# A change to a kernel

A Trainium2 kernel in raw Bass. Each change is traced through the code before it is run; then its result is given, and at the end why.

## The inputs

From the reference program:

~~~python
D_MODEL = 1024
BATCH = 1
SEQ = 512
DEPTH = 2
GRID_W = 64
CTX_LEN = 256
EPS = 1e-6
CONV_K = 3
DN_HEADS = 4
DN_DK = 128
DN_DV = 128
DN_DIRS = 2
DN_CHUNK = 64
ATT_HEADS = 8
ATT_KV_HEADS = 2
ATT_HD = 64
ATT_GROUPS = ATT_HEADS // ATT_KV_HEADS
Q_BLOCK = 128
ROPE_THETA = 10000.0
ROPE_AXIS_DIM = ATT_HD // 2
SC_DIM = D_MODEL
D_FF = 2816
N_EVEN = (DEPTH + 1) // 2
N_ODD = DEPTH // 2
DN_K_W = DN_HEADS * DN_DK
DN_V_W = DN_HEADS * DN_DV
DN_SCAL_W = DN_DIRS * DN_HEADS
ATT_Q_W = ATT_HEADS * ATT_HD
ATT_KV_W = ATT_KV_HEADS * ATT_HD
OFF_DN_K = 0
OFF_DN_V = OFF_DN_K + DN_K_W
OFF_DN_ALPHA = OFF_DN_V + DN_V_W
OFF_DN_BETA = OFF_DN_ALPHA + DN_SCAL_W
OFF_ATT_K = OFF_DN_BETA + DN_SCAL_W
OFF_ATT_V = OFF_ATT_K + ATT_KV_W
KV_COLS = OFF_ATT_V + ATT_KV_W
QO_DN_Q = 0
QO_DN_G = QO_DN_Q + DN_K_W
QO_ATT_Q = QO_DN_G + DN_V_W
Q_COLS = QO_ATT_Q + ATT_Q_W
PROJ_COLS = KV_COLS + Q_COLS
MIX_W = DN_V_W + ATT_Q_W
kernel_name = 'hybrid_deltanet_gqa_shortconv_dit_trunk'
~~~

The reference program's inputs, by name, type and shape:

~~~text
x: float32 [1, 512, 1024]
c: float32 [1, 1024]
ctx: float32 [1, 256, 1024]
c_ctx: float32 [1024]
mod_w: float32 [2, 1024, 6144]
mod_b: float32 [2, 6144]
norm_mix_pre: float32 [2, 1024]
norm_mix_post: float32 [2, 1024]
norm_ffn_pre: float32 [2, 1024]
norm_ffn_post: float32 [2, 1024]
hyb_w_in: float32 [1, 1024, 2832]
hyb_w_out: float32 [1, 1024, 1024]
dn_conv_w: float32 [1, 3, 1536]
dn_a_log: float32 [1, 2, 4]
dn_dt_bias: float32 [1, 2, 4]
dn_out_norm: float32 [1, 128]
att_q_norm: float32 [1, 64]
att_k_norm: float32 [1, 64]
sc_w_in: float32 [1, 1024, 3072]
sc_conv_w: float32 [1, 3, 1024]
sc_w_out: float32 [1, 1024, 1024]
ffn_w_up: float32 [2, 1024, 5632]
ffn_conv_w: float32 [2, 3, 2816]
ffn_w_down: float32 [2, 2816, 1024]
~~~

## The kernel

This version passes the check below. Parts that the changes do not touch are left out, as marked.

~~~python
import numpy as np
from contextlib import ExitStack
import concourse.bass as bass
from concourse import mybir
F32 = mybir.dt.float32
F32R = mybir.dt.float32r
ALU = mybir.AluOpType
ACT = mybir.ActivationFunctionType
AX = mybir.AxisListType
P = 128
D_MODEL, SEQ, CTX = 1024, 512, 256
ALL = CTX + SEQ
EPS = 1e-6
KC = D_MODEL // P
# ... lines 15 to 18 left out
A_HEADS, A_KV, HD = 8, 2, 64
GRID_W, ROPE_THETA = 64, 10000.0
NT = ALL // P
NTC = CTX // P
NL = NT - NTC
LEVELS = 7
CHUNK_ORDER = [[0, 1, 2, 3, 4, 5], [1, 0, 5, 4, 3, 2]]
MODS = 6 * KC
C_ID, C_ONE, C_TRI, C_STRICT, C_LVL, C_BLK = 0, 1, 2, 4, 6, 6 + 2 * LEVELS
NCONST = C_BLK + 1
V_MIXPRE, V_MIXPOST, V_FFNPRE, V_FFNPOST = 0, 16, 32, 48
V_C, V_CCTX, V_DNOUT, V_QN, V_KN, V_SCCONV = 64, 72, 80, 81, 82, 83
V_ROWS = [V_SCCONV + 24, 96, 36, 66, 66]
O_ALPHA, O_AK = 1024, 1040
O_Q, O_G, O_AQ = 1296, 1808, 2320
UW = 256
# ... lines 35 to 40 left out
def hybrid_trunk(nc, A, out):
    ctx = ExitStack()
    with ctx:
        base = [(nc.sbuf_base + 31) // 32 * 32]
        end = nc.sbuf_usable_end
        def place(name, cols, dt=F32, at=None):
            off = base[0] if at is None else at
            t = nc.alloc_sbuf_tensor_at(name, [P, cols], dt, offset=off)
            if at is None:
                base[0] += (cols * 4 + 31) // 32 * 32
            assert off + cols * 4 <= end, (name, off + cols * 4, end)
            return t
        def view(tile, pat, **k):
            return tile[:, :].rearrange(pat, **k)
        const = view(place("const", NCONST * P), "p (k n) -> p k n", n=P)
        x = view(place("x", KC * SEQ), "p (c t) -> p c t", t=SEQ)
        vec = view(place("vec", 5 * P), "p (k n) -> p k n", n=P)
        modv = view(place("modv", 2 * MODS * 2), "p (l m w) -> p l m w", l=2, w=2)
        cvec = view(place("cvec", KC * 2), "p (k w) -> p k w", w=2)
        pre_w = view(place("pre_w", 5 * KC), "p (k c) -> p k c", c=KC)
        post_w = view(place("post_w", 4 * KC), "p (k c) -> p k c", c=KC)
        eps = place("eps", 1)
        odev = place("head_dev", HEADS * NL)
        dev = place("norm_dev", 9 * NL)
        ring_at = base[0]
        raw = [place(f"w_raw{i}", KC * UW) for i in range(2)]
        whi = [place(f"w_hi{i}", KC * UW, F32R) for i in range(2)]
        wlo = [place(f"w_lo{i}", KC * UW, F32R) for i in range(2)]
        tmp_at = base[0]
        tmp = [place(f"tmp{i}", SEQ) for i in range(4)]
        R = base[0]
        K = 1024
        def region(name, cols, at, dt=F32):
            return place(name, cols, dt, R + int(at * K))
        h_hi = view(region("h_hi", KC * SEQ, 88, F32R), "p (c t) -> p c t", t=SEQ)
        h_lo = view(region("h_lo", KC * SEQ, 104, F32R), "p (c t) -> p c t", t=SEQ)
        qy, qz, qx = ([region(f"sum_{n}{i}", SEQ, 104 + 4 * k + 2 * i) for i in range(2)] for k, n in enumerate("yzx"))
        acc_y, acc_z = (region(f"sum_acc_{n}", SEQ, 116 + 2 * k) for k, n in enumerate("yz"))
        xT = view(region("xT", NL * D_MODEL, 104), "p (n c) -> p n c", c=D_MODEL)
        zT = x[:, :, :].rearrange("p c t -> p (c t)").rearrange("p (n c) -> p n c", c=D_MODEL)
        y = view(region("y", KC * SEQ, 88), "p (c t) -> p c t", t=SEQ)
        mid_hi = view(region("mid_hi", FC * SEQ, 0, F32R), "p (c t) -> p c t", t=SEQ)
        mid_lo = view(region("mid_lo", FC * SEQ, 44, F32R), "p (c t) -> p c t", t=SEQ)
        mix_hi = view(region("mix_hi", KC * SEQ, 0, F32R), "p (c t) -> p c t", t=SEQ)
        mix_lo = view(region("mix_lo", KC * SEQ, 16, F32R), "p (c t) -> p c t", t=SEQ)
        cv = view(region("cv", KC * SEQ, 32), "p (c t) -> p c t", t=SEQ)
        xin = view(region("xin", NL * D_MODEL, 0), "p (n c) -> p n c", c=D_MODEL)
# ... lines 88 to 96 stand in the diff
        hc_lo = view(region("hc_lo", KC * CTX, 65, F32R), "p (c t) -> p c t", t=CTX)
        xc = view(region("xc", KC * CTX, 73), "p (c t) -> p c t", t=CTX)
        kT = view(region("kT", HEADS * ALL, 0), "p (h t) -> p h t", t=ALL)
        qT = view(region("qT", HEADS * SEQ, 12), "p (h t) -> p h t", t=SEQ)
        vT = view(region("vT", HEADS * ALL, 20), "p (h t) -> p h t", t=ALL)
        gT = view(region("gT", HEADS * SEQ, 32), "p (h t) -> p h t", t=SEQ)
        aq = view(region("aq", HEADS * SEQ, 40), "p (h t) -> p h t", t=SEQ)
        ak = region("ak", ALL, 48)
        av = region("av", ALL, 51)
        ab = region("ab", ALL, 54)
        nsm = region("item_dev", 96, 57)
        sqt = [region(f"sqt{i}", ALL, 63 + 3 * i) for i in range(2)]
        cosT = region("cosT", SEQ, 58)
        sinT = region("sinT", SEQ, 60)
        oT = view(region("oT", HEADS * SEQ, 57), "p (h t) -> p h t", t=SEQ)
        S = [view(region(f"S{d}", HEADS * P, 65 + 2 * d), "p (h t) -> p h t", t=P) for d in range(2)]
        smallv = view(region("dn_small", 8 * NT * 8, 69), "p (k n c) -> p k n c", k=8, c=8)
        abt = view(region("abt", NT * 16, 70.5), "p (n c) -> p n c", c=16)
        alog = region("alog", 16, 87)
        DT = []
        spots = [88 + 2 * i for i in range(12)], [112, 114, 116, 118] + [71 + 2 * i for i in range(8)]
        for d in range(2):
            t, free = {}, list(spots[d])
            for n in ("tu", "zs", "bl", "ta", "tb", "qg", "kbvn", "bv", "kd", "nw"):
                a0 = free.pop(0)
# ... lines 122 to 125 left out
                v = region(f"dn_{n}{d}", w, a0)
                t[n] = view(v, "p (h t) -> p h t", t=P)
            DT.append(t)
        PTh = [view(region(f"PTh{i}", NT * SEQ, a0, F32R), "p (n t) -> p n t", t=SEQ) for i, a0 in enumerate((88, 57))]
        PTl = [view(region(f"PTl{i}", NT * SEQ, a0, F32R), "p (n t) -> p n t", t=SEQ) for i, a0 in enumerate((100, 69))]
        prob = [region(f"prob{i}", ALL, a0) for i, a0 in enumerate((81, 84, 54))]
# ... lines 132 to 135 left out
        def bank(b, n=512, o=0):
            return PS[:, b * 512 + o:b * 512 + o + n]
        sems = {}
        def sem(name):
            if name not in sems:
                sems[name] = ctx.enter_context(nc.semaphore(name))
            return sems[name]
        def rep(eng, n, body, peel=0):
            for i in range(peel):
                body(i)
            if n - peel > 1:
                with eng.Fori(peel, n) as i:
                    body(i)
            elif n > peel:
                body(peel)
        def cnt(value):
            return max(value, 0) if isinstance(value, int) else value
        PAIRS = MODS - 8
        DN_PAIRS = 24
        def acc_c(j):
            return 3 * (j + 1)
        def landed(j):
            return 16 * (j // MSLOTS + 1)
        def z_count(s, l, d):
            return (s * (LEVELS - 1) + l - 1) * 2 + d + 1
        def u_count(s, l, d):
            return (s * (LEVELS - 1) + l) * 2 + d + 1
        MOD_LEVEL = [LEVELS * (j // 4) + 2 * (j % 4) for j in range(DN_PAIRS)]
        def mod_block(i, lag):
# ... lines 165 to 170 stand in the diff
            if isinstance(u, int):
                return sum(16 * (3 if 12 <= v < 16 else 4 if v in (10, 11) else 1) for v in range(s, u + 1, 2))
            return 8 * (u - s) + 16 + 112
        C = lambda k, n=1: const[:, k:k + n, :].rearrange("p k n -> p (k n)")
        ident, ones = C(C_ID), C(C_ONE)
        rv = [view(t, "p (k n) -> p k n", n=UW) for t in raw]
        wh = [view(t, "p (k n) -> p k n", n=UW) for t in whi]
        wl = [view(t, "p (k n) -> p k n", n=UW) for t in wlo]
        f32 = lambda a: a.bitcast(F32)
        R1C, R2C, SXX, SU, SV = (dev[:, 2 * NL + NL * i:3 * NL + NL * i] for i in range(5))
        ACC, TURNED = KC - 1, len(TURN_AT)
        def yz_adds(j, t):
            return 2 * (ACC - 1) * j + (2 if j < 3 else 1) * t
        def xz_count(j, t):
            return (KC + ACC - 1) * j + t + 1 + min(max(t - 1, 0), ACC - 1)
        def out_base(j):
            return (0, 4, 4, 0)[j]
        def up_base(f, par):
            return 4 * ((par + f) % 2)
        def spare(j):
# ... lines 191 to 193 left out
        def norm_sums(j, q):
            return bank(sum_bank(j, q), NL, NL * q)
        def bc(a, n):
            return a.unsqueeze(2).to_broadcast([a.shape[0], a.shape[1], n])
        def bh(a, n):
            return a.unsqueeze(1).to_broadcast([a.shape[0], n, a.shape[1]])
# ... lines 200 to 205 left out
        def hyb_bank(u, stream, r):
            return bank(4 + u % 2, CTX, r * CTX) if stream == "ctx" else bank(LAT_BANK[u, r])
        def conv_jobs(u):
            if u < 4 or u in (6, 7):
                kind, first = (kT, 0) if u < 2 else (vT, 4) if u < 4 else (qT, 8)
                for stream in ("ctx", "lat") if u < 4 else ("lat",):
                    for r in range(2):
                        hd = 2 * (u % 2) + r
                        cols = slice(0, SEQ) if u > 4 else slice(0, CTX) if stream == "ctx" else slice(CTX, ALL)
# ... lines 215 to 218 left out
        ITEM_BANK = (6, 4, 5)
        ITEMS_IN = {6: (0,), 7: (1, 2), 8: (3,), 9: (4, 5), 10: (6, 7), 11: (8, 9)}
        def item_group(e):
            return min(e // 4, 2)
        def item_col(e, j):
            return e * NT + j if e < 4 else 4 * NT + (e - 4) * NL + j if e < 8 else 4 * (NT + NL) + 2 * (NL * (e - 8) + j)
        item_cols = [slice(0, 4 * NT), slice(4 * NT, 4 * (NT + NL)), slice(4 * (NT + NL), 4 * (NT + NL) + 8 * NL + 2 * NT)]
        def att_part(l):
            if l < 4:
                return aq[:, l, :], item_col(8 + l, 0), vec[:, 0, V_QN:V_QN + 1]
            cols, j = ((slice(CTX, ALL), NTC), (slice(0, CTX), 0))[l - 4]
            return ak[:, cols], item_col(12, j), vec[:, 0, V_KN:V_KN + 1]
        def rope_tile(e):
            return aq[:, e, :] if e < 4 else ak[:, CTX:ALL]
        block = ctx.enter_context(nc.Block())
        @block.sync
        def _(sp):
            w_in = A["hyb_w_in"][0].rearrange("(k p) n -> p k n", p=P)
            w_out = A["hyb_w_out"][0]
            sc_in = A["sc_w_in"][0].rearrange("(k p) n -> p k n", p=P)
# ... lines 239 to 256 stand in the diff
                s = j % MSLOTS
                layer, part = divmod(8 + j, MODS // 2)
                src = A["mod_w"][layer].rearrange("(k p) n -> p k n", p=P)[:, :, part * UW:(part + 1) * UW]
                if j >= MSLOTS:
                    sp.wait_ge(sem("mod_done"), 2 * (j - MSLOTS + 1))
# ... lines 262 to 272 stand in the diff
                s = u % 2
                if u == 4:
                    sp.wait_ge(sem("h"), 2 * KC)
                raw_free(u)
                if u < 4:
                    sp.dma_start(rv[s][:, :, :], w_in[:, :, u * UW:(u + 1) * UW]).then_inc(sem(f"w_raw{s}"), 16)
                elif u == 4:
                    sp.dma_start(rv[s][:, :, :], w_in[:, :, O_AK:O_AK + UW]).then_inc(sem(f"w_raw{s}"), 16)
                elif u == 5:
                    sp.dma_start(rv[s][:, :, 0:P], w_in[:, :, O_ALPHA:O_ALPHA + P]).then_inc(sem(f"w_raw{s}"), 16)
                elif u < 8:
                    sp.dma_start(rv[s][:, :, :], w_in[:, :, O_Q + (u - 6) * UW:O_Q + (u - 5) * UW]).then_inc(sem(f"w_raw{s}"), 16)
                elif u < 10:
                    sp.dma_start(rv[s][:, :, :], w_in[:, :, O_G + (u - 8) * UW:O_G + (u - 7) * UW]).then_inc(sem(f"w_raw{s}"), 16)
                else:
                    for r in range(2):
                        for a in range(2):
                            o, to = O_AQ + a * 4 * HD + (2 * (u - 10) + r) * HD, r * P + a * HD
                            sp.dma_start(rv[s][:, :, to:to + HD], w_in[:, :, o:o + HD]).then_inc(sem(f"w_raw{s}"), 16)
            def load_wout(u):
                s, q = u % 2, u - U_WOUT
                raw_free(u)
                cols = slice(q * UW, (q + 1) * UW)
                sp.dma_start(rv[s][:, 0:4, :], w_out[0:512, cols].rearrange("(k p) n -> p k n", p=P)).then_inc(sem(f"w_raw{s}"), 16)
                for a in range(2):
                    part = w_out[512 + 256 * a:768 + 256 * a, cols]
                    sp.dma_start(rv[s][HD * a:HD * (a + 1), 4:8, :], part.rearrange("(t p) n -> p t n", p=HD)).then_inc(sem(f"w_raw{s}"), 16)
            sp.wait_ge(sem("tile"), 2 * U_WOUT)
            sp.dma_start(cosT[:, :], A["cos"]).then_inc(sem("rope_in"), 16)
            sp.dma_start(sinT[:, :], A["sin"]).then_inc(sem("rope_in"), 16)
            for j in range(PAIRS):
                load_mod_pair(j)
            sp.wait_ge(sem("mod_done"), 2 * PAIRS)
# ... lines 306 to 309 left out
            def ffn_loads(f, U_UP, U_DOWN):
                def upb(i):
                    for part in range(2):
                        u = 2 * i + (U_UP + part)
                        raw_free(u)
                        o = i * UW
                        sp.dma_start(rv[part][:, :, :], up[f][:, :, bass.ds(o + part * D_FF, UW)]).then_inc(sem(f"w_raw{part}"), 16)
                rep(sp, FC // 2, upb)
                def downb(i):
                    for q in range(6):
# ... lines 320 to 322 left out
                        o = i * (2 * UW) + (q // 3) * UW
                        sp.dma_start(rv[q % 2][:, 0:nk, :], down[f][:, k0:k0 + nk, bass.ds(o, UW)]).then_inc(sem(f"w_raw{q % 2}"), 16)
                rep(sp, 2, downb)
            ffn_loads(0, U_UP0, U_DOWN0)
            def cxb(i):
                for part in range(2):
                    raw_free(2 * i + (U_SCIN + part))
                    sp.dma_start(rv[part][:, :, :], sc_in[:, :, bass.ds(i * UW + (1 + part) * D_MODEL, UW)]).then_inc(sem(f"w_raw{part}"), 16)
            rep(sp, 4, cxb)
            def sqb(src, U0):
                def body(i):
                    for s in range(2):
                        raw_free(2 * i + (U0 + s))
                        sp.dma_start(rv[s][:, :, :], src[:, :, bass.ds(i * (2 * UW) + s * UW, UW)]).then_inc(sem(f"w_raw{s}"), 16)
                rep(sp, 2, body)
# ... lines 338 to 340 left out
            for n in range(NL):
                sp.wait_ge(sem("out_ev"), n + 1)
                sp.dma_start(out[0, n * P:(n + 1) * P, :], xT[:, n, :]).then_inc(sem("stored"), 16)
            sp.wait_ge(sem("stored"), 16 * NL)
        @block.tensor
        def _(pe):
            mm, tr = nc.tensor.matmul, nc.tensor.transpose
# ... lines 348 to 367 left out
            def sum_columns(sq, idx, n, first, last):
                for j in range(n // P):
                    i = mm(bank(6, 1, NL * idx + j), sq[:, j * P:(j + 1) * P], ones[:, 0:1],
                           start=first and j == 0, stop=last and j == n // P - 1)
                return i
            def rows(idx, n, b):
                pe.wait_ge(sem("rstd"), idx + 1)
                for j in range(n // P):
                    i = mm(bank(b, P, j * P), dev[:, NL * idx + j:NL * idx + j + 1].to_broadcast([P, P]), ident,
                           start=True, stop=True)
                i.then_inc(sem("rrow"), 1)
            def post_stat(idx, n=SEQ, b=5):
                pe.wait_ge(sem("sqadd"), sq_adds(idx + 1))
                sum_columns((tmp if idx else ctmp)[2], idx, n, True, True).then_inc(sem("stat"), 1)
                rows(idx, n, b)
            pe.wait_ge(sem("const_in"), 16)
            pe.wait_ge(sem("vec_in"), 16 * 16)
            for k, r in enumerate(V_ROWS):
                i = tr(bank(7 if k < 4 else 6, r, P * (k % 4)), vrow[0:r, k, :], const[0:r, C_ID, 0:r])
            i.then_inc(sem("vecT"), 1)
            pe.wait_ge(sem("ctx_in"), 16)
            for c in range(KC):
                if c % 2 == 0:
                    pe.wait_ge(sem("cev"), cnt(c // 2 - 1))
                for n in range(NTC):
                    i = tr(bank(4 + c // 2 % 2, P, (c % 2) * CTX + n * P), cin[:, n, c * P:(c + 1) * P], ident)
                if c % 2:
                    i.then_inc(sem("xT"), 1)
            pe.wait_ge(sem("x_in"), 16)
            for c in range(KC):
                pe.wait_ge(sem("xev"), cnt(c - 3))
                for n in range(NL):
                    i = tr(bank(c % 4, P, n * P), xin[:, n, c * P:(c + 1) * P], ident)
                i.then_inc(sem("xT"), 1)
# ... lines 402 to 423 stand in the diff
                if e == 4:
# ... lines 425 to 430 stand in the diff
                i.then_inc(sem("nst"), 1)
            lat = 2
            pe.wait_ge(sem("w_lo"), 1)
            mm3_first([bank(4, CTX, r * CTX) for r in range(2)], 0, hc_hi, hc_lo, 0, (None, "ctx_tile"), True)
            mm3_first([bank(r) for r in range(2)], 0, h_hi, h_lo, KC, ("tile", "tile"))
            for u in range(1, U_WOUT):
                s = u % 2
                tiles = 1 if u == 5 else 2
                cols = lambda w, k, r: w[s][:, k, r * P:(r + 1) * P]
                pe.wait_ge(sem("w_lo"), u + 1)
                if u < 6:
                    if u >= 2:
                        pe.wait_ge(sem("ev"), cnt(EV[u - 2, "ctx"]))
                    for r in range(tiles):
                        i = mm3(bank(4 + u % 2, CTX, r * CTX), lambda w, k: cols(w, k, r), KC, hc_hi, hc_lo, s)
                    i.then_inc(sem("ctx_tile" if u < 5 else "tile"), 1)
                for r in range(tiles):
                    if lat >= 4:
                        pe.wait_ge(sem("ev"), cnt(EV_LAT[lat - 4]))
                    i = mm3(bank(lat % 4), lambda w, k: cols(w, k, r), KC, h_hi, h_lo, s)
                    i.then_inc(sem("tile"), 1)
                    lat += 1
                for e in ITEMS_IN.get(u - 1, ()):
                    item_stat(e)
                if u == 7:
                    pe.wait_ge(sem("ev"), EV[5, "lat"])
                    for n in range(NT):
# ... lines 458 to 463 stand in the diff
                        i = mm(bank(5, 8 * NT, 64 * j), w, gm, start=True, stop=True)
                    i.then_inc(sem("gsum"), 1)
            def item_rows(e):
                n = items[e][1]
                b = 2 * (e % 2)
                pe.wait_ge(sem("nrc"), item_group(e) + 1)
                pe.wait_ge(sem("nrm"), cnt(e - 1))
                for j in range(n // P):
                    c0 = item_col(e, j)
                    i = mm(bank(b, P, j * P), nsm[:, c0:c0 + 1].to_broadcast([P, P]), ident, start=True, stop=True)
                i.then_inc(sem("nrow"), 1)
            def att_rows(l):
                t, c0, _ = att_part(l)
                pe.wait_ge(sem("nrc"), 3)
                pe.wait_ge(sem("nrm"), 8 + l)
                for j in range(t.shape[1] // P):
                    for half in range(2):
                        c = c0 + 2 * j + half
                        i = mm(bank(6, P, j * P)[HD * half:HD * (half + 1)], nsm[:, c:c + 1].to_broadcast([P, HD]),
                               ident, start=True, stop=True)
# ... lines 484 to 507 left out
            for s in range(NT):
# ... lines 509 to 526 left out
                for d in range(2):
# ... lines 528 to 530 left out
                    for h in range(HEADS):
                        i = tr(bank(b0 + 1, P, h * P), kT[:, h, tok], ident)
# ... lines 533 to 535 left out
                    for h in range(HEADS):
                        i = tr(bank(b0 + 2, P, h * P), vT[:, h, tok], ident)
# ... lines 538 to 608 left out
            for n in range(NT):
                i = tr(bank(4 + n // 4, P, P * (n % 4)), av[:, n * P:(n + 1) * P], ident)
            i.then_inc(sem("Vatr"), 1)
            for h in range(HEADS):
                pe.wait_ge(sem("osq"), h + 1)
                for j in range(NL):
                    i = mm(bank(6, 1, NL * (9 + h) + j), tmp[h][:, j * P:(j + 1) * P], ones[:, 0:1], start=True, stop=True)
            i.then_inc(sem("ost"), 1)
            pe.wait_ge(sem("orc"), 1)
            for h in range(HEADS):
                for j in range(NL):
                    i = mm(bank(h, P, j * P), odev[:, NL * h + j:NL * h + j + 1].to_broadcast([P, P]), ident,
# ... lines 621 to 623 left out
            def turn(i):
                pe.wait_ge(sem("Pn"), 2 * i + 2)
                pe.wait_ge(sem("PT"), i)
                for n in range(NT):
                    j = tr(bank(4 + n // 4, P, P * (n % 4)), prob[i % 3][:, n * P:(n + 1) * P], ident)
# ... lines 629 to 642 left out
            pe.wait_ge(sem("on"), 2 * HEADS)
            for i in range(A_HEADS * NQ + NQ + 1):
                if i < A_HEADS * NQ:
                    hh, qt = divmod(i, NQ)
                    t, half = hh % 4, hh // 4
                    r = slice(HD * half, HD * (half + 1))
# ... lines 649 to 651 left out
                    mm(bank(b + 1, CTX), aq[r, t, qt * P:(qt + 1) * P], ak[r, 512:768], start=True, stop=True).then_inc(sem("sc"), 1)
# ... lines 653 to 680 left out
            def sum_of(src, j, q, first=False, last=False):
                for n in range(NL):
                    i = mm(bank(sum_bank(j, q), 1, NL * q + n), src[:, n * P:(n + 1) * P], ones[:, 0:1],
                           start=first and n == 0, stop=last and n == NL - 1)
                return i
            def warm(b, n):
                for i in range(n):
                    mm(bank(b), ident, const[:, C_ID:C_ID + 4, :].rearrange("p k n -> p (k n)"), start=True, stop=True)
# ... lines 689 to 719 left out
            def out_units(u0, j, ready, count):
                b0 = out_base(j)
                for u in range(4):
# ... lines 723 to 725 left out
                    if u == 0:
# ... lines 727 to 730 left out
                        for k in range(KC):
                            pe.wait_ge(sem(ready), count(k))
# ... lines 733 to 748 left out
            def turn_tile(src, n_done):
# ... lines 750 to 752 left out
                for n in range(NL):
                    i = tr(bank(spare(3), P, n * P), src[:, n * P:(n + 1) * P], ident)
                i.then_inc(sem("tg"), 1)
            def turn_last(c):
                pe.wait_ge(sem("yev"), 3 * KC + c + 1)
                for n in range(NL):
                    i = tr(bank(spare(3) + 1 + n // 2, P, 2 * P * (n % 2) + P * (c - TURNED)), y[:, c, n * P:(n + 1) * P], ident)
# ... lines 760 to 806 left out
            def rows_of(col, b):
                for n in range(NL):
                    i = mm(bank(b, P, n * P), col[:, n:n + 1].to_broadcast([P, P]), ident, start=True, stop=True)
                return i
            def boundary(j):
                last_sums(j)
                if j < 3:
                    pe.wait_ge(sem("rstd"), 2 * j + 3)
                    rows_of(R1C, spare(j)).then_inc(sem("rrow"), 1)
                    warm(spare(j) + 1, 1)
                    pe.wait_ge(sem("rstd"), 2 * j + 4)
# ... lines 818 to 849 left out
            ffn(1, U_UP1, U_DOWN1)
            boundary(3)
            turn_last(KC - 1)
        @block.scalar
        def _(act):
            def split_hi(u, s):
                act.wait_ge(sem(f"w_raw{s}"), rawcount(u, s))
                act.wait_ge(sem("tile"), cnt(2 * u - 2))
                nc.scalar.activation(whi[s][:, :], raw[s][:, :], ACT.Copy).then_inc(sem("w_hi"), 1)
            def first_squares(idx, src, n, waits):
                for c in range(KC):
                    waits(c)
                    if c >= 2:
                        act.wait_ge(sem("sqadd"), sq_adds(idx) + c - 1)
                    nc.scalar.activation((tmp if idx else ctmp)[c % 2][:, 0:n], src(c), ACT.Square).then_inc(sem("sq"), 1)
            def deviation(idx, n):
                act.wait_ge(sem("stat"), idx + 1)
                cols = slice(NL * idx, NL * idx + n // P)
                nc.scalar.activation(dev[:, cols], bank(6)[:, cols], ACT.Sqrt, scale=1.0 / D_MODEL,
                                     bias=eps[:, :]).then_inc(sem("sd"), 1)
            def h_high(hb, out_, n, shift):
# ... lines 871 to 876 stand in the diff
            first_squares(0, lambda c: xc[:, c, :], CTX, lambda c: act.wait_ge(sem("cev"), c // 2 + 1))
# ... lines 878 to 884 stand in the diff
            h_high(1, h_hi, SEQ, lambda c: modv[:, 0, c, 0:1])
            def products(slot):
                for k in range(KC):
                    i = nc.scalar.activation(slot[:, k, :], slot[:, k, :], ACT.Copy, scale=cvec[:, k, 0:1])
                i.then_inc(sem("mod_prod"), 1)
            def square(e):
                t, n = items[e]
                if e >= 2:
                    act.wait_ge(sem("nst"), e - 1)
                nc.scalar.activation(sqt[e % 2][:, 0:n], t, ACT.Square).then_inc(sem("nsq"), 1)
            def group_sd(g):
                act.wait_ge(sem("nst"), ITEM_GROUPS[g][-1] + 1)
                nc.scalar.activation(nsm[:, item_cols[g]], bank(ITEM_BANK[g])[:, item_cols[g]], ACT.Sqrt,
                                     scale=1.0 / HD if g == 2 else 1.0, bias=eps[:, :]).then_inc(sem("nsd"), 1)
            dnw = lambda k, j: vec[:, 2, 12 * k + j:12 * k + j + 1]
            for u in range(U_WOUT):
                act.wait_ge(sem("tile"), 2 * u + 2)
                if u + 2 < U_WOUT:
                    split_hi(u + 2, u % 2)
                jobs = list(conv_jobs(u))
                for stream, r, dst, ps, j in jobs:
# ... lines 906 to 918 left out
                if u == 8:
# ... lines 920 to 929 left out
                    nc.scalar.activation(e1, e1, ACT.Ln, bias=const[:, C_ONE, 0:1]).then_inc(sem("gate_a"), 1)
# ... lines 931 to 988 left out
            nc.scalar.activation(odev[:, :], bank(6, HEADS * NL, 9 * NL), ACT.Sqrt, scale=1.0 / DK,
# ... lines 990 to 993 left out
                act.wait_ge(sem("on"), 2 * h + 2)
# ... lines 995 to 1002 left out
            def head_hi(hh):
                half, t = hh // 4, hh % 4
                r = slice(HD * half, HD * (half + 1))
                act.wait_ge(sem("pv"), hh + 1)
                nc.scalar.activation(mix_hi[r, 4 + t, :], bank(6)[r], ACT.Copy).then_inc(sem("ahh"), 1)
            for i in range(A_HEADS * NQ + NQ + 2):
                if 2 <= i < A_HEADS * NQ + 2:
                    turn_hi(i - 2)
                if i < A_HEADS * NQ:
                    act.wait_ge(sem("mx"), 2 * i + 2)
                    act.wait_ge(sem("Ptr"), cnt(i - 2))
                    nc.scalar.activation(prob[i % 3][:, :], bank(2 * (i % 2), ALL), ACT.Exp, scale=HD ** -0.5,
# ... lines 1015 to 1044 left out
            def boundary(j, u, hb, shift):
                act.wait_ge(sem("stat"), 2 * j + 3)
                nc.scalar.activation(R1C, norm_sums(j, 0), ACT.Sqrt, scale=1.0 / D_MODEL, bias=eps[:, :]).then_inc(sem("sd"), 1)
                if j < 3:
                    split_hi(u, 1)
                    act.wait_ge(sem("bs"), 5 * (j + 1))
                    nc.scalar.activation(R2C, SXX, ACT.Sqrt, scale=1.0 / D_MODEL, bias=eps[:, :]).then_inc(sem("sd"), 1)
# ... lines 1052 to 1099 left out
            scw = lambda k, j: vec[:, 0, bass.ds(j + (V_SCCONV + 8 * k), 1)]
# ... lines 1101 to 1130 left out
        def _(dve):
            V = nc.vector
            def split_lo(u, s):
                dve.wait_ge(sem("w_hi"), u + 1)
                V.tensor_tensor(wlo[s][:, :], raw[s][:, :], f32(whi[s][:, :]), ALU.subtract).then_inc(sem("w_lo"), 1)
            def rstd(idx, n):
                dve.wait_ge(sem("sd"), idx + 1)
                cols = slice(NL * idx, NL * idx + n // P)
                V.reciprocal(dev[:, cols], dev[:, cols]).then_inc(sem("rstd"), 1)
            def apply_pre(hb, X, t4, row, n, pre, shift, hi, lo):
                def low(c):
                    dve.wait_ge(sem("h_hi"), KC * hb + c + 1)
                    V.scalar_tensor_tensor(out=lo[:, c, :], in0=t4[c % 2][:, 0:n], scalar=shift(c),
                                               in1=f32(hi[:, c, :]), op0=ALU.add, op1=ALU.subtract).then_inc(sem("h"), 1)
                for c in range(KC):
                    if c >= 2:
                        low(c - 2)
                        dve.wait_ge(sem("h"), cnt(KC * hb + c - 1))
                    V.scalar_tensor_tensor(out=t4[c % 2][:, 0:n], in0=X(c), scalar=pre_w[:, pre, c:c + 1],
                                               in1=row, op0=ALU.mult, op1=ALU.mult).then_inc(sem("t"), 1)
                low(KC - 2)
                low(KC - 1)
            V.memset(eps[:, :], EPS)
            dve.wait_ge(sem("vecT"), 1)
            for k, r in enumerate(V_ROWS):
                i = V.tensor_copy(vec[:, k, 0:r], bank(7 if k < 4 else 6, r, P * (k % 4)))
            i.then_inc(sem("vec"), 1)
            for p in range(KC // 2):
                dve.wait_ge(sem("xT"), p + 1)
                V.tensor_copy(xc[:, 2 * p:2 * p + 2, :].rearrange("p c t -> p (c t)"), bank(4 + p % 2)).then_inc(sem("cev"), 1)
# ... lines 1161 to 1176 stand in the diff
            dve.wait_ge(sem("modv"), 1)
            def pre_weights(k, l, m, w, row):
                return V.scalar_tensor_tensor(out=pre_w[:, k, :], in0=modv[:, l, m:m + KC, w], scalar=1.0,
                                              in1=vec[:, 0, row:row + KC], op0=ALU.add, op1=ALU.mult)
# ... lines 1181 to 1190 stand in the diff
                V.reciprocal(nsm[:, item_cols[g]], nsm[:, item_cols[g]]).then_inc(sem("nrc"), 1)
            dnw = lambda k, j: vec[:, 2, 12 * k + j:12 * k + j + 1]
            n1 = n2 = 0
            for u in range(U_WOUT):
                if u + 2 < U_WOUT:
                    split_lo(u + 2, u % 2)
                jobs = list(conv_jobs(u))
                for stream in ("ctx", "lat"):
                    mine = [j for j in jobs if j[0] == stream]
                    for _, r, dst, ps, j in mine:
                        dve.wait_ge(sem("cv1"), cnt(n1 + 2 - r if stream == "ctx" else n1 + 1))
                        n = dst.shape[1]
                        V.scalar_tensor_tensor(out=dst[:, 1:n], in0=ps[:, 0:n - 1], scalar=dnw(0, j), in1=dst[:, 1:n],
                                                   op0=ALU.mult, op1=ALU.add).then_inc(sem("cv2"), 1)
                        n1 += 1
                    for _, r, dst, ps, j in mine:
                        dve.wait_ge(sem("cv2"), n2 + 1)
                        n = dst.shape[1]
                        V.scalar_tensor_tensor(out=dst[:, 0:n - 1], in0=ps[:, 1:n], scalar=dnw(2, j),
                                                   in1=dst[:, 0:n - 1], op0=ALU.mult, op1=ALU.add).then_inc(sem("ev"), 1)
                        n2 += 1
                if not jobs:
                    for e in EVENTS:
# ... lines 1214 to 1216 left out
                        cols = slice(0, CTX) if stream == "ctx" else slice(CTX, ALL)
# ... lines 1218 to 1263 left out
            def att_normed(l):
                t, _, w = att_part(l)
                dve.wait_ge(sem("nrow"), 9 + l)
                V.scalar_tensor_tensor(out=t, in0=t, scalar=w, in1=bank(6, t.shape[1]), op0=ALU.mult,
# ... lines 1268 to 1372 left out
            def norm_weights():
# ... lines 1374 to 1377 left out
                pre_weights(1, 0, 4 * KC, 0, V_FFNPRE)
                pre_weights(2, 1, KC, 0, V_MIXPRE + KC)
                pre_weights(3, 1, 4 * KC, 0, V_FFNPRE + KC)
                for k, l, m, row in ((0, 0, 2, V_MIXPOST), (1, 0, 5, V_FFNPOST), (2, 1, 2, V_MIXPOST + KC), (3, 1, 5, V_FFNPOST + KC)):
# ... lines 1382 to 1389 left out
            for h in range(HEADS):
                dve.wait_ge(sem("orow"), h + 1)
                V.scalar_tensor_tensor(out=oT[:, h, :], in0=oT[:, h, :], scalar=vec[:, 0, V_DNOUT:V_DNOUT + 1],
                                           in1=bank(h), op0=ALU.mult, op1=ALU.mult).then_inc(sem("on"), 1)
                dve.wait_ge(sem("on"), 2 * h + 1)
                V.tensor_tensor(oT[:, h, :], oT[:, h, :], gT[:, h, :], ALU.mult).then_inc(sem("on"), 1)
# ... lines 1396 to 1410 left out
            def head_lo(hh):
                half, t = hh // 4, hh % 4
                r = slice(HD * half, HD * (half + 1))
                dve.wait_ge(sem("ahh"), hh + 1)
                V.tensor_tensor(mix_lo[r, 4 + t, :], bank(6)[r], f32(mix_hi[r, 4 + t, :]), ALU.subtract).then_inc(sem("mix0"), 1)
            for i in range(A_HEADS * NQ + NQ + 2):
                if i < A_HEADS * NQ:
# ... lines 1418 to 1420 left out
                    V.tensor_scalar(stat[:, 32 + i:33 + i], stat[:, i:i + 1], -HD ** -0.5, None, ALU.mult).then_inc(sem("mx"), 1)
# ... lines 1422 to 1427 left out
                if i == A_HEADS * NQ:
                    split_lo(U_WOUT, 0)
                    split_lo(U_WOUT + 1, 1)
# ... lines 1431 to 1441 left out
            def y_units(u0, j):
                for u in range(4):
# ... lines 1444 to 1446 left out
                    if u < 3:
                        split_lo(u0 + u + 2, u % 2)
            def boundary(j, u, pre, hb, shift):
                dve.wait_ge(sem("sd"), 2 * j + 3)
                V.reciprocal(R1C, R1C).then_inc(sem("rstd"), 1)
                dve.wait_ge(sem("rstd"), 2 * j + 3)
# ... lines 1453 to 1459 left out
                if j == 0:
                    dve.wait_ge(sem("rstd"), 2)
                V.tensor_tensor(SXX, SXX, SU, ALU.add).then_inc(sem("bs"), 1)
                dve.wait_ge(sem("bs"), 5 * j + 4)
                V.tensor_scalar(SXX, SXX, 0.0, None, ALU.max).then_inc(sem("bs"), 1)
                dve.wait_ge(sem("sd"), 2 * j + 4)
                V.reciprocal(R2C, R2C).then_inc(sem("rstd"), 1)
# ... lines 1467 to 1476 left out
                for c in range(KC):
# ... lines 1478 to 1487 left out
                    if c == 1:
                        split_lo(u, 1)
                low(KC - 1)
            def last_boundary():
                dve.wait_ge(sem("sd"), 9)
                V.reciprocal(R1C, R1C).then_inc(sem("rstd"), 1)
                dve.wait_ge(sem("rstd"), 9)
# ... lines 1495 to 1497 left out
                for n in range(NL):
# ... lines 1499 to 1502 left out
            def conv(src, acc, w, name, count, last):
                for r in range(2):
                    V.scalar_tensor_tensor(out=acc(r)[:, 1:SEQ], in0=src(r)[:, 0:SEQ - 1], scalar=w(0, r),
                                               in1=acc(r)[:, 1:SEQ], op0=ALU.mult, op1=ALU.add).then_inc(sem(name), 1)
                for r in range(2):
                    dve.wait_ge(sem(name), count(r))
                    V.scalar_tensor_tensor(out=acc(r)[:, 0:SEQ - 1], in0=src(r)[:, 1:SEQ], scalar=w(2, r),
                                               in1=acc(r)[:, 0:SEQ - 1], op0=ALU.mult, op1=ALU.add).then_inc(sem(last), 1)
            def ffn(f, U_UP, U_DOWN):
                def up_pair(i, par, j0):
# ... lines 1513 to 1515 left out
                    split_lo(u + 2, 0)
# ... lines 1517 to 1520 left out
                    split_lo(u + 3, 1)
# ... lines 1522 to 1535 left out
                for i in range(2):
                    for q in range(6):
# ... lines 1538 to 1542 left out
                        if not (i == 1 and (q == 5 or f and q == 4)):
                            split_lo(u + 2, q % 2)
# ... lines 1545 to 1549 left out
            def cx(i, par, j0):
                tl = lambda r: 2 * i + (2 * j0 + r)
                flat = lambda r: cv[:, bass.ds(tl(r), 1), :].rearrange("p c t -> p (c t)")
                split_lo(2 * i + (U_SCIN + 2 * j0 + 2), 0)
                split_lo(2 * i + (U_SCIN + 2 * j0 + 3), 1)
# ... lines 1555 to 1559 left out
                conv(lambda r: tmp[2 * par + r], flat,
                     lambda k, r: vec[:, 0, bass.ds(2 * i + (2 * j0 + r + V_SCCONV + 8 * k), 1)],
# ... lines 1562 to 1566 left out
            def gate_b(i):
                for s in range(2):
                    split_lo(2 * i + (U_SCIN + 8 + s + 2), s)
# ... lines 1570 to 1586 left out
        def _(pool):
            G = nc.gpsimd
            def post_squares(idx):
                t4, n = (tmp, SEQ) if idx else (ctmp, CTX)
# ... lines 1591 to 1659 left out
def constants():
# ... lines 1661 to 1663 left out
    c[:, C_ID] = r == q
# ... lines 1665 to 1671 left out
    c[:, C_BLK] = r // HD == q // HD
    t = np.arange(SEQ)
    inv = (np.float32(ROPE_THETA) ** (-np.arange(0, HD // 2, 2, dtype=np.float32) / np.float32(HD // 2))).astype(np.float32)
    ang = np.concatenate([(t // GRID_W).astype(np.float32)[:, None] * inv, (t % GRID_W).astype(np.float32)[:, None] * inv], 1)
    pair = (i % HD) // 2
    cos = np.cos(ang).T[pair].astype(np.float32)
    sin = np.sin(ang).T[pair].astype(np.float32) * np.where(i % 2 == 0, -1, 1).astype(np.float32)[:, None]
    return {"const": c.reshape(P, NCONST * P), "cos": np.ascontiguousarray(cos), "sin": np.ascontiguousarray(sin)}
_INS = ['x', 'c', 'ctx', 'c_ctx', 'mod_w', 'mod_b', 'norm_mix_pre', 'norm_mix_post', 'norm_ffn_pre', 'norm_ffn_post',
        'hyb_w_in', 'hyb_w_out', 'dn_conv_w', 'dn_a_log', 'dn_dt_bias', 'dn_out_norm', 'att_q_norm', 'att_k_norm',
        'sc_w_in', 'sc_conv_w', 'sc_w_out', 'ffn_w_up', 'ffn_conv_w', 'ffn_w_down']
def kernel(**inputs):
# ... lines 1684 to 1688 left out
    args = {name: nc.dram_tensor(f"in_{name}", a.shape, mybir.dt.from_np(a.dtype), kind="ExternalInput").ap()
# ... lines 1690 to 1694 left out
~~~

## The check

Each version is built for the chip and then run in the instruction-level simulator with its race detector on. The run must end, and the outputs must be finite and agree with the reference within bounds. A version can fail by a data race, a semaphore race, a deadlock, NaN or inf, wrong values, a read of memory that it has not written, or a refusal by the build. The simulator fills memory that was never written with NaN and refuses most reads of bytes that still belong to an earlier tile. The race detector takes semaphore waits and drains, with what follows from them, as order. Queue order serves between TensorE's matmuls and transposes, except in the row-tile case below; on another engine it does not order a compute instruction's write after an earlier compute instruction's read, whatever the distance. It also counts as data races, when nothing orders them, two engines on one PSUM bank and 32-partition quadrant, reads included; two matmuls from different row tiles of one tiling mode into one bank and quadrant; and two Pool instructions in which different Q7 cores both read or both write the same 16 partitions, the cores being counted from each operand's start partition. A wait on an engine's compute instruction covers its earlier compute instructions. Most reads of SBUF or PSUM bytes last written under another tensor's name are refused, padding included.

## Change 1, to the kernel above

~~~diff
--- before.py
+++ after.py
@@ -88,9 +88,8 @@
         cin = view(region("cin", NTC * D_MODEL, 16), "p (n c) -> p n c", c=D_MODEL)
         vrow = view(region("vrow", 5 * P, 24), "p (k n) -> p k n", n=P)
         ctmp = [region(f"ctmp{i}", CTX, 48 + i) for i in range(4)]
-        mraw_a = [view(place(f"mod_raw_a{i}", KC * UW, F32, a0), "p (k n) -> p k n", n=UW) for i, a0 in
+        mraw_a = [place(f"mod_raw_a{i}", 16 * P, F32, a0) for i, a0 in
                   enumerate([ring_at + KC * UW * 4 * j for j in range(2, 6)] + [R + j * K for j in (32, 40, 96, 104)])]
-        mod_row = region("mod_row", 16 * P, 88)
         mraw_c = [view(place(f"mod_raw_c{i}", KC * UW, F32, ring_at + KC * UW * 4 * i), "p (k n) -> p k n", n=UW)
                   for i in range(MSLOTS)]
         hc_hi = view(region("hc_hi", KC * CTX, 57, F32R), "p (c t) -> p c t", t=CTX)
@@ -165,6 +164,7 @@
             return [j for j in range(DN_PAIRS, PAIRS) if 7 * (j - DN_PAIRS) // 4 + lag == i]
         def mod_at(q, lag):
             return [j for j, q0 in enumerate(MOD_LEVEL) if q0 + lag == q]
+        MOD_IN = ["mod_a0", "mod_a0", "mod_a1", "mod_a1", "mod_a2", "mod_a2", "mod_a3", "mod_a4"]
         def sq_adds(idx):
             return KC * idx
         def rawcount(u, s):
@@ -239,18 +239,7 @@
             sc_out = A["sc_w_out"][0].rearrange("(k p) n -> p k n", p=P)
             up = [A["ffn_w_up"][f].rearrange("(k p) n -> p k n", p=P) for f in range(2)]
             down = [A["ffn_w_down"][f].rearrange("(k p) n -> p k n", p=P) for f in range(2)]
-            sp.dma_start(const[:, :, :].rearrange("p k n -> p (k n)"), A["const"]).then_inc(sem("const_in"), 16)
-            rows = lambda a: a.rearrange("l (c p) -> (l c) p", p=P)
-            for k, r, a in ((0, V_MIXPRE, rows(A["norm_mix_pre"])), (0, V_MIXPOST, rows(A["norm_mix_post"])),
-                            (0, V_FFNPRE, rows(A["norm_ffn_pre"])), (0, V_FFNPOST, rows(A["norm_ffn_post"])),
-                            (0, V_C, rows(A["c"])), (0, V_CCTX, A["c_ctx"].rearrange("(c p) -> c p", p=P)),
-                            (0, V_DNOUT, A["dn_out_norm"]), (0, V_SCCONV, rows(A["sc_conv_w"][0])),
-                            (1, 0, rows(A["mod_b"])), (2, 0, rows(A["dn_conv_w"][0])),
-                            (3, 0, rows(A["ffn_conv_w"][0])), (4, 0, rows(A["ffn_conv_w"][1]))):
-                sp.dma_start(vrow[r:r + a.shape[0], k, :], a).then_inc(sem("vec_in"), 16)
-            for half in range(2):
-                sp.dma_start(vrow[V_QN:V_QN + 1, 0, half * HD:(half + 1) * HD], A["att_q_norm"]).then_inc(sem("vec_in"), 16)
-                sp.dma_start(vrow[V_KN:V_KN + 1, 0, half * HD:(half + 1) * HD], A["att_k_norm"]).then_inc(sem("vec_in"), 16)
+            sp.dma_start(const[:, 0:2, :].rearrange("p k n -> p (k n)"), A["const"][:, 0:2 * P]).then_inc(sem("const_in"), 16)
             sp.dma_start(cin[:, :, :], A["ctx"][0].rearrange("(n p) c -> p n c", p=P)).then_inc(sem("ctx_in"), 16)
             sp.dma_start(xin[:, :, :], A["x"][0].rearrange("(n p) c -> p n c", p=P)).then_inc(sem("x_in"), 16)
             def load_mod_pair(j):
@@ -262,11 +251,12 @@
                 sp.dma_start(mraw_c[s][:, :, :], src).then_inc(sem(f"mod_in{s}"), 16)
             def raw_free(u):
                 sp.wait_ge(sem("w_lo"), cnt(u - 1))
-            for j in range(8):
-                src = A["mod_w"][0].rearrange("(k p) n -> p k n", p=P)[:, :, j * UW:(j + 1) * UW]
-                sp.dma_start(mraw_a[j][:, :, :], src).then_inc(sem(f"mod_a{j // 2}"), 16)
-            for u in range(2):
-                sp.dma_start(rv[u][:, :, :], w_in[:, :, u * UW:(u + 1) * UW]).then_inc(sem(f"w_raw{u}"), 16)
+            for k in range(KC):
+                if k == KC - 1:
+                    sp.dma_start(rv[0][:, :, :], w_in[:, :, 0:UW]).then_inc(sem("w_raw0"), 16)
+                sp.dma_start(mraw_a[k][:, :], A["mod_w"][0][k * P:(k + 1) * P, 0:16 * P]).then_inc(sem(MOD_IN[k]), 16)
+            sp.dma_start(rv[1][:, :, :], w_in[:, :, UW:2 * UW]).then_inc(sem("w_raw1"), 16)
+            sp.dma_start(const[:, 2:, :].rearrange("p k n -> p (k n)"), A["const"][:, 2 * P:]).then_inc(sem("const_rest"), 16)
             sp.dma_start(alog[:, 0:8], A["dn_a_log"][0].rearrange("d h -> (d h)").unsqueeze(0).to_broadcast([P, 8])).then_inc(sem("gate_in"), 16)
             sp.dma_start(alog[:, 8:16], A["dn_dt_bias"][0].rearrange("d h -> (d h)").unsqueeze(0).to_broadcast([P, 8])).then_inc(sem("gate_in"), 16)
             for u in range(2, 12):
@@ -402,22 +392,17 @@
             pe.wait_ge(sem("vec"), 1)
             pe.wait_ge(sem("cvec"), 2)
             pe.wait_ge(sem("xev"), KC)
-            for j in range(8):
-                if j % 2 == 0:
-                    pe.wait_ge(sem(f"mod_a{j // 2}"), 32)
-                if j == 2:
+            for k in range(KC):
+                if k in (0, 2, 4, 6, 7):
+                    pe.wait_ge(sem(MOD_IN[k]), 16 * MOD_IN.count(MOD_IN[k]))
+                if k == 3:
                     post_stat(0, CTX, 5)
-                if j == 4:
+                if k == 6:
                     post_stat(1, SEQ, 3)
-                if j >= 2:
-                    pe.wait_ge(sem("mrow"), j - 1)
-                for k in range(KC):
-                    i = mm(bank(j % 2, UW)[0:2], cvec[:, k, :], mraw_a[j][:, k, :], start=k == 0, stop=k == KC - 1)
+                for m in range(16):
+                    i = mm(bank(7, 2, 2 * m), mraw_a[k][:, m * P:(m + 1) * P], cvec[:, k, :],
+                           start=k == 0 and m == 0, stop=k == KC - 1 and m == 15)
                 i.then_inc(sem("mod_a"), 1)
-            pe.wait_ge(sem("mrow"), 8)
-            for m in range(16):
-                i = tr(bank(7, 2, 2 * m), mod_row[0:2, m * P:(m + 1) * P], const[0:2, C_ID, 0:2])
-            i.then_inc(sem("mod_a"), 1)
             def item_stat(e):
                 g = item_group(e)
                 pe.wait_ge(sem("nsq"), e + 1)
@@ -425,6 +410,7 @@
                     pe.wait_ge(sem("abt"), 1)
                 if e == 8:
                     pe.wait_ge(sem("gcv"), 3)
+                    pe.wait_ge(sem("const_rest"), 16)
                 for j in range(items[e][1] // P):
                     i = mm(bank(ITEM_BANK[g], 1 if e < 8 else 2, item_col(e, j)), sqt[e % 2][:, j * P:(j + 1) * P],
                            ones[:, 0:1] if e < 8 else const[:, C_BLK, 0:P:HD], start=True, stop=True)
@@ -458,6 +444,7 @@
                         i = tr(bank(4, 16, 16 * n), ab[0:16, n * P:(n + 1) * P], const[0:16, C_ID, 0:16])
                     i.then_inc(sem("abT"), 1)
                 if u == 10:
+                    pe.wait_ge(sem("const_rest"), 16)
                     pe.wait_ge(sem("g"), 1)
                     gm = smallv[:, 0].rearrange("p n c -> p (n c)")
                     for j, w in enumerate((C(C_TRI), C(C_TRI + 1), ones)):
@@ -871,6 +858,17 @@
                 for c in range(KC):
                     act.wait_ge(sem("t"), KC * hb + c + 1)
                     nc.scalar.activation(out_[:, c, :], (ctmp if hb == 0 else tmp)[c % 2][:, 0:n], ACT.Identity, bias=shift(c)).then_inc(sem("h_hi"), 1)
+            rows = lambda a: a.rearrange("l (c p) -> (l c) p", p=P)
+            for k, r, a in ((0, V_MIXPRE, rows(A["norm_mix_pre"])), (0, V_MIXPOST, rows(A["norm_mix_post"])),
+                            (0, V_FFNPRE, rows(A["norm_ffn_pre"])), (0, V_FFNPOST, rows(A["norm_ffn_post"])),
+                            (0, V_C, rows(A["c"])), (0, V_CCTX, A["c_ctx"].rearrange("(c p) -> c p", p=P)),
+                            (0, V_DNOUT, A["dn_out_norm"]), (0, V_SCCONV, rows(A["sc_conv_w"][0])),
+                            (1, 0, rows(A["mod_b"])), (2, 0, rows(A["dn_conv_w"][0])),
+                            (3, 0, rows(A["ffn_conv_w"][0])), (4, 0, rows(A["ffn_conv_w"][1]))):
+                act.dma_start(vrow[r:r + a.shape[0], k, :], a).then_inc(sem("vec_in"), 16)
+            for half in range(2):
+                act.dma_start(vrow[V_QN:V_QN + 1, 0, half * HD:(half + 1) * HD], A["att_q_norm"]).then_inc(sem("vec_in"), 16)
+                act.dma_start(vrow[V_KN:V_KN + 1, 0, half * HD:(half + 1) * HD], A["att_k_norm"]).then_inc(sem("vec_in"), 16)
             act.wait_ge(sem("vec"), 1)
             for w, row in enumerate((V_C, V_CCTX)):
                 nc.scalar.activation(cvec[:, :, w], vec[:, 0, row:row + KC], ACT.Silu).then_inc(sem("cvec"), 1)
@@ -878,7 +876,7 @@
             first_squares(1, lambda c: x[:, c, :], SEQ, lambda c: act.wait_ge(sem("xev"), c + 1))
             deviation(0, CTX)
             deviation(1, SEQ)
-            act.wait_ge(sem("mod_a"), 8)
+            act.wait_ge(sem("mod_a"), 4)
             split_hi(0, 0)
             split_hi(1, 1)
             h_high(0, hc_hi, CTX, lambda c: modv[:, 0, c, 1:2])
@@ -1161,16 +1159,12 @@
             for c in range(KC):
                 dve.wait_ge(sem("xT"), KC // 2 + c + 1)
                 V.tensor_copy(x[:, c, :], bank(c % 4)).then_inc(sem("xev"), 1)
-            for j in range(8):
-                if j == 2:
-                    rstd(0, CTX)
-                if j == 4:
-                    dve.wait_ge(sem("sd"), 2)
-                    V.tensor_copy(SXX, bank(6)[:, NL:2 * NL])
-                    rstd(1, SEQ)
-                dve.wait_ge(sem("mod_a"), j + 1)
-                V.tensor_copy(mod_row[0:2, j * UW:(j + 1) * UW], bank(j % 2, UW)[0:2]).then_inc(sem("mrow"), 1)
-            dve.wait_ge(sem("mod_a"), 9)
+            rstd(0, CTX)
+            dve.wait_ge(sem("sd"), 2)
+            V.tensor_copy(SXX, bank(6)[:, NL:2 * NL])
+            rstd(1, SEQ)
+            split_lo(0, 0)
+            dve.wait_ge(sem("mod_a"), 8)
             dve.wait_ge(sem("vec"), 1)
             V.tensor_tensor(modv[:, 0, 0:16, :], bank(7, 32).rearrange("p (m w) -> p m w", w=2),
                             bc(vec[:, 1, 0:16], 2), ALU.add).then_inc(sem("modv"), 1)
@@ -1181,10 +1175,9 @@
             pre_weights(0, 0, KC, 0, V_MIXPRE)
             pre_weights(4, 0, KC, 1, V_MIXPRE).then_inc(sem("norm_w"), 1)
             dve.wait_ge(sem("norm_w"), 1)
-            split_lo(0, 0)
-            split_lo(1, 1)
             dve.wait_ge(sem("rrow"), 2)
             apply_pre(0, lambda c: xc[:, c, :], ctmp, bank(5, CTX), CTX, 4, lambda c: modv[:, 0, c, 1:2], hc_hi, hc_lo)
+            split_lo(1, 1)
             apply_pre(1, lambda c: x[:, c, :], tmp, bank(3), SEQ, 0, lambda c: modv[:, 0, c, 0:1], h_hi, h_lo)
             def recip(g):
                 dve.wait_ge(sem("nsd"), g + 1)
~~~

### Trace

1. The hunks in order.
 - `mraw_a` becomes eight flat tiles of 16*P = 2048 fp32 columns; `mod_row` goes.
 - `MOD_IN` names five load semaphores.
 - SP: the const load shrinks to blocks 0 and 1, and the small vector loads leave this queue.
 - SP: `mod_w` loads by row chunk k, raw loads are reordered, and the rest of const counts on `const_rest`.
 - PE: modulation accumulates straight into bank 7; `mrow` waits and transposes go.
 - PE: `const_rest` waits at e == 8 and u == 10.
 - ACT: it issues the 16 vector loads; its wait becomes `mod_a` 4.
 - DVE: the `mod_row` copies go, `split_lo(0, 0)` moves before `modv`, `split_lo(1, 1)` after `apply_pre(0, ...)`.

2. Space. 2048*4 = 8 KiB, the same as KC*UW*4 = 8*256*4. Places are unchanged: slots 2 to 5 of the ring (whi0, whi1, wlo0, wlo1), then R+32, 40, 96, 104 K. Removing `mod_row` frees bytes; no printed line still names it.

3. Load semaphores. k = 0,1 count on mod_a0, 2,3 on mod_a1, 4,5 on mod_a2, 6 on mod_a3, 7 on mod_a4. PE waits at k = 0, 2, 4 for 16*2 = 32 and at 6, 7 for 16. Could a partial count meet a wait with two loads sharing a semaphore? Each wait is for the full total of that semaphore, and the Trainium skill (DMA page) states that the full count means all data landed. This holds.

4. Modulation values. Tile k holds rows k*128..k*128+127 and columns 0..2047. `mm(bank(7, 2, 2*m), mraw_a[k][:, m*P:(m+1)*P], cvec[:, k, :])` gives partition p, column 2m+w the sum over the chunk of mod_w[kP+i, mP+p]*cvec[i,k,w]. The old transposes put row w, column mP+p at the same spot. Stationary is 128x128, moving 128x2, output 128x2: legal fp32 shapes, 32 columns in one bank. `modv` reads `bank(7, 32)` as (m w), which agrees.

5. Accumulation flags. Sixteen groups share bank 7, and only k=0, m=0 has start. Does a group lose or inherit a sum? The Trainium skill's PSUM page states that the first flag clears the bits of the whole bank over the written quadrants, and a later unflagged matmul overwrites where the bit is clear. At k=0, m=1 column 2 is clear and is overwritten; at k=1, m=0 column 0 is set and adds; at k=7, m=15 it adds last. The interposed `post_stat` calls write banks 6, 5 and 3, so no other start hits bank 7. The earlier vrow transposes in bank 7 were read by DVE before `vec`, for which PE waits. No partial sum is lost.

6. Banks around it. `post_stat(0, CTX, 5)` writes 6 and 5, `post_stat(1, SEQ, 3)` 6 and 3. DVE reads of 4, 5 and 0 to 3 end by xev = 8, waited for before the loop. Can the second statistic write bank 6 while ACT reads the first? `rows(0)` waits rstd >= 1, which follows sd from `deviation(0)`; PE is past that before k=6. SXX is copied after sd >= 2, so it shares the bank with no ACT read. DVE's bank 7 read follows mod_a 8, the last matmul. Ordered.

7. Waiting cycle. PE at k=3 needs rstd 1: DVE `rstd(0)` needs sd 1, ACT needs stat 1, which PE gives before `rows`. ACT reaches there after `first_squares(1)`, fed by xev and the pool. PE at k=6 gives stat 2, ACT gives sd 2, DVE copies SXX and gives rstd 2. ACT then waits mod_a 4, given after k=3, before k=6. `split_hi(0,0)` needs the w_raw0 load, which SP issues without any wait. DVE `split_lo(0,0)` gets w_hi 1, then mod_a 8. The order is acyclic.

8. Overwriting the ring. `split_hi` 0 and 1 write whi0 and whi1, bytes of tiles 0 and 1; `split_lo` 0 and 1 write wlo0 and wlo1, bytes of tiles 2 and 3. Is mod_a 4 early? Increments come at the last matmul of each k, so 4 means k = 0..3 done, exactly the four ring tiles. DVE inherits that through w_hi. Tiles 6 and 7 lie under h_hi (88 to 104) and h_lo (104 to 120); those writes follow t, which follows modv and mod_a 8. Tiles 4 and 5 lie under gT and aq, written far later. The lower wait is sufficient.

9. Raw ring and w_lo. split_lo 0, then 1, then 2 onward keeps the numbering. SP reloads raw0 at u=2 after w_lo 1, raw1 at u=3 after w_lo 2. PE's first products need w_lo 1 and u=1 needs w_lo 2; DVE issues split_lo(1) between the two `apply_pre` calls with w_hi 2 already independent of h. ACT does both split_hi calls before `h_high`. No stall.

10. Split constants. const_in covers blocks 0 and 1: ident, ones, and the slices `const[0:r, C_ID, 0:r]` and `C_ONE`. C_TRI is read at u == 10 after const_rest; C_BLK at e == 8 after its own wait. Do C_STRICT and C_LVL have an order? The readers of C_LVL stand in omitted lines; PE's wait precedes `gsum`, which precedes the printed delta stage, and later PE reads follow in queue order. Warm reads blocks 0..3 long after. The two loads write disjoint columns.

11. Vector loads on ACT. They are plain HBM to SBUF copies, legal on that queue by the skill's DMA page. Twelve plus four make 16, counting 256, the value PE awaits. They stand before `act.wait_ge(sem("vec"), 1)`, so that wait cannot block its own source. vrow's rows are filled as before, under the same name.

12. Other waiters on `mod_a` or `mrow` may stand in left-out lines; no printed one remains that needs 9. Removing `mrow` took only the bank 0/1 reuse guards, and those banks no longer serve modulation; their next PE write comes after xev = 8.

13. Weighing. No printed line leads to a fault. The riskiest new access is the split writing whi and wlo over the modulation tiles with mod_a 4 instead of 8; the increment after k = 3 closes it. The shared bank 7 accumulation is closed by the single start together with the single stop, at `k == KC - 1 and m == 15`. The unseen mask readers leave some doubt. The forecast is that the version passes.

Verdict before the run: it passes the check (chance of passing: 86 in 100).

### Result

The version passed the check. It also gave the right result on a Trainium2 chip.

## Why change 1 passed

A near version failed with a semaphore race:

~~~text
SemaphoreRace: SP (I-175) increments semaphore 100:const_in from 16 to 32 and is not ordered after PE (I-556)'s wait for it >= 16, which can be met by SP (I-162) (incremented it to 16) and also by this update: on hardware the wait may pass after either.
~~~

From that version to this one:

~~~diff
--- before.py
+++ after.py
@@ -257,5 +257,5 @@
                 sp.dma_start(mraw_a[k][:, :], A["mod_w"][0][k * P:(k + 1) * P, 0:16 * P]).then_inc(sem(MOD_IN[k]), 16)
             sp.dma_start(rv[1][:, :, :], w_in[:, :, UW:2 * UW]).then_inc(sem("w_raw1"), 16)
-            sp.dma_start(const[:, 2:, :].rearrange("p k n -> p (k n)"), A["const"][:, 2 * P:]).then_inc(sem("const_in"), 16)
+            sp.dma_start(const[:, 2:, :].rearrange("p k n -> p (k n)"), A["const"][:, 2 * P:]).then_inc(sem("const_rest"), 16)
             sp.dma_start(alog[:, 0:8], A["dn_a_log"][0].rearrange("d h -> (d h)").unsqueeze(0).to_broadcast([P, 8])).then_inc(sem("gate_in"), 16)
             sp.dma_start(alog[:, 8:16], A["dn_dt_bias"][0].rearrange("d h -> (d h)").unsqueeze(0).to_broadcast([P, 8])).then_inc(sem("gate_in"), 16)
@@ -402,5 +402,5 @@
                 for m in range(16):
                     i = mm(bank(7, 2, 2 * m), mraw_a[k][:, m * P:(m + 1) * P], cvec[:, k, :],
-                           start=k == 0 and m == 0, stop=k == KC - 1)
+                           start=k == 0 and m == 0, stop=k == KC - 1 and m == 15)
                 i.then_inc(sem("mod_a"), 1)
             def item_stat(e):
@@ -411,5 +411,5 @@
                 if e == 8:
                     pe.wait_ge(sem("gcv"), 3)
-                    pe.wait_ge(sem("const_in"), 32)
+                    pe.wait_ge(sem("const_rest"), 16)
                 for j in range(items[e][1] // P):
                     i = mm(bank(ITEM_BANK[g], 1 if e < 8 else 2, item_col(e, j)), sqt[e % 2][:, j * P:(j + 1) * P],
@@ -445,5 +445,5 @@
                     i.then_inc(sem("abT"), 1)
                 if u == 10:
-                    pe.wait_ge(sem("const_in"), 32)
+                    pe.wait_ge(sem("const_rest"), 16)
                     pe.wait_ge(sem("g"), 1)
                     gm = smallv[:, 0].rearrange("p n c -> p (n c)")
~~~

The most fragile place is the splitting of the `const` load in two. The first trips of PE need only blocks 0 and 1, behind `pe.wait_ge(sem("const_in"), 16)`; the rest is loaded later and counts on its own `const_rest`, awaited with 16 at `e == 8` and `u == 10`.

The near version put both loads on `const_in` and waited for 32 later. Its message says that SP (I-175) raises `const_in` from 16 to 32 without being ordered after PE (I-556)'s wait for 16, which either load could meet. I-162 is likely the first const load, I-175 the second, and I-556 PE's opening wait.

The deciding rule is in the message, and the Trainium skill's DMA page supports it: a DMA's engines finish independently, so when two DMAs in flight share a semaphore, parts of both can fill a count of 16 before the first has landed. Ident and ones could then be stale; on a chip that is not run for the near version. The paired `MOD_IN` semaphores do not have this fault: each is awaited only for its full total, 32.

The other risk, overwriting the ring tiles under `whi` and `wlo`, is closed by `act.wait_ge(sem("mod_a"), 4)`, since tiles 0 to 3 occupy it.

The trace in hindsight. The forecast was right. Steps 8 and 10 carried it, with step 5 for the shared bank 7 accumulation. One clause of step 12 is false: removing `mrow` did not take only the bank 0/1 reuse guards, for `pe.wait_ge(sem("mrow"), 8)` also held PE's transposes until DVE's copies into `mod_row` were done. Those copies and transposes went with it, so nothing is left unguarded.

Step 3 put the right question, whether a partial count can meet a wait, to the `MOD_IN` loads only. Step 10 checked that reads follow `const_rest` and that the loads write disjoint columns, but did not ask whether the second load could meet the wait for `const_in` 16, the near version's fault.

Steps 7, 10 and 12 leaned on left-out lines: the pool's additions, the mask readers and other waiters. The pass settles those doubts for the checker, and the chip run gave the right result.

To carry over. When one DMA load is split in two, check that an early wait for the first part's count cannot be met by increments of the second; give the parts separate semaphores, wait only for the total, or order the second part's increments after the early wait or after the first part's increments.
